# A change to a kernel

A Trainium2 kernel in raw Bass. Each change is traced through the code before it is run; then its result is given, and at the end why.

## The inputs

From the reference program:

~~~python
D_MODEL = 1024
BATCH = 1
SEQ = 512
DEPTH = 1
DEC_BATCH = 8
DEC_SEQ = 16
PAST_LEN = 1024
CHUNK = 64
GLA_BLOCK = 16
EPS = 1e-6
SSD_HEADS = 16
SSD_HEAD_DIM = 64
SSD_INNER = SSD_HEADS * SSD_HEAD_DIM
SSD_GROUPS = 2
SSD_STATE = 128
SSD_CONV = 4
SSD_CONV_DIM = SSD_INNER + 2 * SSD_GROUPS * SSD_STATE
GLA_HEADS = 4
GLA_DK = 128
GLA_DV = 256
GLA_RANK = 16
GLA_TAU = 16.0
ML_HEADS = 4
ML_DK = 256
ML_DV = 256
ML_INNER = ML_HEADS * ML_DV
FFN_HIDDEN = -(-8 * D_MODEL // (3 * 256)) * 256
IN_SPLITS = (SSD_INNER, SSD_CONV_DIM, SSD_HEADS,
             GLA_HEADS * GLA_DK, GLA_HEADS * GLA_DK, GLA_HEADS * GLA_DV,
             GLA_HEADS * GLA_DV, GLA_RANK,
             ML_HEADS * ML_DK, ML_HEADS * ML_DK, ML_INNER,
             ML_HEADS, ML_HEADS, ML_INNER,
             3 * D_MODEL)
IN_DIM = sum(IN_SPLITS)
kernel_name = 'gated_parallel_ssd_gla_mlstm_stream_step'
~~~

The reference program's inputs, by name, type and shape:

~~~text
x_prompt: float32 [1, 512, 1024]
x_sample: float32 [8, 16, 1024]
c_prompt: float32 [1, 1024]
c_sample: float32 [8, 1024]
state_ssd_conv: float32 [1, 8, 3, 1536]
state_ssd: float32 [1, 8, 16, 64, 128]
state_gla: float32 [1, 8, 4, 128, 256]
state_mlstm_c: float32 [1, 8, 4, 256, 256]
state_mlstm_n: float32 [1, 8, 4, 256]
state_mlstm_m: float32 [1, 8, 4]
w_ada: float32 [1, 1024, 6144]
b_ada: float32 [1, 6144]
g_pre_mix: float32 [1, 1024]
g_post_mix: float32 [1, 1024]
g_pre_ffn: float32 [1, 1024]
g_post_ffn: float32 [1, 1024]
w_in: float32 [1, 1024, 12840]
ssd_conv_w: float32 [1, 4, 1536]
ssd_conv_b: float32 [1, 1536]
ssd_dt_bias: float32 [1, 16]
ssd_a_log: float32 [1, 16]
ssd_d: float32 [1, 16]
ssd_norm: float32 [1, 1024]
gla_w_gate: float32 [1, 16, 512]
gla_b_gate: float32 [1, 512]
gla_norm: float32 [1, 1024]
ml_b_i: float32 [1, 4]
ml_b_f: float32 [1, 4]
ml_b_o: float32 [1, 1024]
ml_norm: float32 [1, 1024]
b_branch: float32 [1, 3072]
w_br_ssd: float32 [1, 1024, 1024]
w_br_gla: float32 [1, 1024, 1024]
w_br_ml: float32 [1, 1024, 1024]
w_out: float32 [1, 1024, 1024]
w_ffn_gate: float32 [1, 1024, 2816]
w_ffn_up: float32 [1, 1024, 2816]
w_ffn_down: float32 [1, 2816, 1024]
~~~

## The kernel

This version passes the check below. Parts that the changes do not touch are left out, as marked.

~~~python
from contextlib import ExitStack
import numpy as np
import concourse.bass as bass
from concourse import mybir
F32 = mybir.dt.float32
F32R = mybir.dt.float32r
BF16 = mybir.dt.bfloat16
ALU = mybir.AluOpType
ACT = mybir.ActivationFunctionType
AX = mybir.AxisListType.X
P = 128
D = 1024
KT = D // P
SEQ, DEC_B, DEC_S = 512, 8, 16
T = SEQ + DEC_B * DEC_S
NT = T // P
NPT = SEQ // P
HALF = T // 2
NSTREAM = 1 + DEC_B
# ... lines 20 to 27 left out
CB = 512
# ... lines 29 to 54 left out
        same = seg[:, None] == seg[None, :]
# ... lines 56 to 78 left out
    def sem(self, name):
        if name not in self.sems:
            self.sems[name] = self.stack.enter_context(self.nc.semaphore(self.tag + name))
        return self.sems[name]
# ... lines 83 to 97 left out
def over(ap, axis, n):
    ap = ap.unsqueeze(axis)
    shape = list(ap.shape)
    shape[axis] = n
    return ap.to_broadcast(shape)
def rows_of(ap, n):
    return ap.partition_broadcast(n)
ADA_FIRST = 2 * D // CB
ADA_ALL = 6 * D // CB
QUADS = 4
QW = QUADS * CB
def ada_product(nc, acc, c_t, w, k):
    for j in range(QUADS):
        last = nc.tensor.matmul(acc[j * 32:(j + 1) * 32, :], c_t[:, k, :], w[:, j * CB:(j + 1) * CB],
                                start=(k == 0), stop=(k == KT - 1))
    return last
# ... lines 114 to 119 left out
        self.nc, self.stack, self.tag, self.all, self.shared, self.own = nc, stack, tag, sems, shared, {}
        self.single = single
    def sem(self, name):
        if self.shared is None or name in self.single:
            return self.all.sem(self.tag + name)
        if name not in self.own:
            self.own[name] = self.shared.take()
        return self.own[name]
# ... lines 128 to 137 left out
class Stage:
    PREV = ()
# ... lines 140 to 143 left out
    def end(self, eng):
        eng.drain().then_inc(self.m.sem("finished"), 1)
CW = 256
WINO_BANK = (0, 1, 4, 2, 3, 0, 3)
class Chunk:
    def __init__(self, kind, how, pieces, dst=0, units=None):
        self.kind, self.how, self.pieces, self.dst = kind, how, pieces, dst
        self.n_units = units or (4 if kind == "CM" else NT)
class Projection:
# ... lines 153 to 158 stand in the diff
        E = m.sem
        self.raw = m.sb("raw", [P, 2, KT, CW])
        self.hi = m.sb("hi", [P, 2, KT, CW], F32R)
        self.lo = m.sb("lo", [P, 2, KT, CW], F32R)
        self.acc = m.ps("acc", [P, 2, 512])
        self.tm_out = m.sb("tm_out", [P, self.RING, CW])
        self.cm_out = m.sb("cm_out", [P, self.RING, HALF])
# ... lines 166 to 171 stand in the diff
        self.tabulate()
    def how(self, u):
        return self.chunks[self.units[u][0]].how
    def tabulate(self):
        U, N = len(self.units), len(self.chunks)
        self.first, self.final = [None] * N, [None] * N
        self.ring, self.nth, self.bank, self.rank = [], [], [], []
        seen, tm, cm, used = {}, 0, 0, [0] * 8
        for u, (n, x) in enumerate(self.units):
# ... lines 181 to 183 left out
            self.nth.append(seen.get(how, 0))
            seen[how] = self.nth[-1] + 1
# ... lines 186 to 194 stand in the diff
        u_out = self.first[self.first_of("out")]
        self.blocks, self.free_at, held, at = {}, {}, [None] * 8, None
        for n, c in enumerate(self.chunks):
# ... lines 198 to 240 left out
        self.index = {job: k for k, job in enumerate([(0, 0), (0, 1)] + [job for sp in self.splits for job in sp])}
# ... lines 242 to 245 left out
    def buffers(self, n):
        s = self.slot[n]
        if s >= 2:
            c = slice((s - 2) * CW, (s - 1) * CW)
            own = self.merge.yt[0]
            return self.raw_x[:, s - 2], own[0][:, :, c], own[1][:, :, c]
        return self.raw[:, s], self.hi[:, s], self.lo[:, s]
    def load(self, sp, n):
        s = self.slot[n]
        before = [k for k in range(n) if self.slot[k] == s]
# ... lines 256 to 264 left out
    def split_hi(self, act, n, q):
        if self.chunks[n].how in ("wino", "down"):
            return self.block_hi(act, n, q)
        raw, hi, _ = self.buffers(n)
# ... lines 269 to 276 left out
        self.nc.scalar.activation(hi[:, k, 0:w], raw[:, k, 0:w], ACT.Copy).then_inc(self.hi_done, 1)
    def split_lo(self, dve, n, q):
        if self.chunks[n].how in ("wino", "down"):
            return self.block_lo(dve, n, q)
        raw, hi, lo = self.buffers(n)
        w, k = self.width(n), slice(4 * q, 4 * q + 4)
        dve.wait_ge(self.hi_done, self.index[n, q] + 1)
        self.nc.vector.tensor_tensor(lo[:, k, 0:w], raw[:, k, 0:w], hi[:, k, 0:w].bitcast(F32), ALU.subtract
                                     ).then_inc(self.lo_done, 1)
# ... lines 286 to 294 left out
        own = self.blocks[n, q]
        flat = part[:].rearrange("p s k c -> p (s k c)")[:, own[0] * 512:(own[-1] + 1) * 512]
        return flat if self.chunks[n].how == "down" else flat.rearrange("p (k c) -> p k c", k=4)
    def block_hi(self, act, n, q):
# ... lines 299 to 303 left out
        self.nc.scalar.activation(self.block(self.hi, n, q), self.block_source(n, q), ACT.Copy).then_inc(self.hi_done, 1)
    def block_lo(self, dve, n, q):
        if self.chunks[n].how == "wino":
            self.ffn.sum(dve, n, q)
        dve.wait_ge(self.hi_done, self.index[n, q] + 1)
        self.nc.vector.tensor_tensor(self.block(self.lo, n, q), self.block_source(n, q),
                                     self.block(self.hi, n, q).bitcast(F32), ALU.subtract).then_inc(self.lo_done, 1)
    def out(self, u):
        b = self.bank[u]
        return self.acc[:, b] if b < 2 else self.mx[:, b - 2]
    def unit_out(self, n, x):
        return self.out(self.first[n] + x)[:, 0:HALF]
    def multiply(self, pe, u):
# ... lines 317 to 319 left out
        hi, lo = self.buffers(n)[1:] if c.how not in ("wino", "down") else (None, None)
        if c.how == "wino":
            pe.wait_ge(self.lo_done, self.index[n, x] + 1)
        elif u == self.first[n]:
            pe.wait_ge(self.lo_done, self.index[n, self.last_job[n]] + 1)
        if self.rank[u]:
            pe.wait_ge(self.read[self.bank[u]], self.rank[u])
# ... lines 327 to 330 left out
        ahi, alo = self.acts(c)
# ... lines 332 to 335 left out
        elif c.how == "up":
            self.norm.ready(pe, x)
        if c.kind == "CM":
# ... lines 339 to 347 stand in the diff
        else:
            tok = slice(x * P, (x + 1) * P)
            out = self.out(u)[:, 0:CW]
            for k in range(KT):
                nc.tensor.matmul(out, ahi[:, k, tok], lo[:, k], start=(k == 0), stop=False)
# ... lines 353 to 360 left out
    def evicted(self, eng, u):
        eng.wait_ge(self.read[self.bank[u]], self.rank[u] + 1)
    def act_unit(self, act, u):
# ... lines 364 to 369 left out
            self.act_late(act, u - 1)
        if u >= 2:
# ... lines 372 to 378 stand in the diff
            self.ring_free(act, u)
            if c.how == "copy_cm":
                nc.scalar.activation(out, acc[:, 0:HALF], ACT.Copy).then_inc(read, 1)
# ... lines 382 to 385 left out
        elif c.how in ("copy_tm", "silu_tm"):
# ... lines 387 to 389 left out
            if c.how == "copy_tm":
                nc.scalar.activation(out, acc[:, 0:CW], ACT.Copy).then_inc(read, 1)
            else:
                nc.scalar.activation(out, acc[:, 0:CW], ACT.Tanh, scale=0.5).then_inc(self.tanh_done, 1)
# ... lines 394 to 408 left out
    def act_late(self, act, u):
        how = self.how(u)
        if how == "bias_tm":
            out = self.tm_out[:, self.ring[u] % self.RING, :]
            self.evicted(act, u)
            self.nc.scalar.activation(out, out, ACT.Tanh, scale=0.5).then_inc(self.biased, 1)
# ... lines 415 to 424 left out
        if c.how in self.CM:
# ... lines 426 to 430 left out
        elif c.how in self.TM:
# ... lines 432 to 436 left out
    def dve_unit(self, dve, u):
        nc = self.nc
        n, x = self.units[u]
# ... lines 440 to 446 stand in the diff
            nc.vector.scalar_tensor_tensor(out, out, 1.0, acc[:, 0:CW], ALU.add, ALU.mult).then_inc(read, 1)
        elif c.how == "bias_tm":
# ... lines 449 to 470 left out
        if u and c.how not in ("wino", "down", "merge"):
            self.dve_late(dve, u - 1)
    def dve_late(self, dve, u):
        how = self.how(u)
# ... lines 475 to 498 left out
    def take_early(self, act, u):
        n, x = self.units[u]
        act.wait_ge(self.acc_full, u + 1)
        self.conv.take(act, self.chunks[n].dst + x // 2, x % 2, self.out(u), self.read[self.bank[u]])
    def warm_load(self, sp, n):
        self.load(sp, n)
# ... lines 505 to 513 stand in the diff
        r = self.ring[u]
        eng.wait_ge(self.cm_stored[r % self.RING], 16 * (r // self.RING + 1))
# ... lines 516 to 522 stand in the diff
        self.hi, self.lo, self.c_t, self.table, self.masks, self.table_src = *acts, c_t, table, masks, table_src
        self.c_all, self.x_rows, self.b_ada, self.mods, self.negs = c_all, x_rows, b_ada, mods, negs
        self.w_k = w_ada[0].rearrange("(k p) n -> p k n", p=P)
        self.x, self.xt = x, xt
        self.w = m.sb("w", [P, KT, QW])
        self.c_rows, self.c_silu = m.sb("c_rows", [NSTREAM, D]), m.sb("c_silu", [NSTREAM, D])
        self.junk = m.sb("junk", [P, D])
        self.bias, self.rows = m.sb("bias", [P, CB]), m.sb("rows", [P, CB])
        self.stat = m.sb("stat", [P, NT, 3])
# ... lines 532 to 539 stand in the diff
            sp.dma_start(self.c_rows[s:NSTREAM if s else 1, :], self.c_all[s]).then_inc(E("c_in"), 16)
# ... lines 541 to 553 stand in the diff
    def act_start(self, act):
        E, nc = self.m.sem, self.nc
        self.conv.load_rows(act)
        act.wait_ge(E("c_in"), 32)
        nc.scalar.activation(self.c_silu[:], self.c_rows[:], ACT.Silu).then_inc(E("silu"), 1)
        for t in range(NT + 1):
# ... lines 560 to 563 left out
            if t:
                for q in range(2):
                    act.wait_ge(E("tr"), 2 * (t - 1) + q + 1)
                    nc.scalar.activation(self.xt[:, 4 * q:4 * q + 4, (t - 1) * P:t * P],
                                         self.mx[:, 2 * ((t - 1) % 2) + q, :].rearrange("p (k c) -> p k c", k=4), ACT.Copy
# ... lines 569 to 586 stand in the diff
        nc.gpsimd.memset(self.power[:], -0.5)
        pool.drain()
        for t in range(NT):
            pool.wait_ge(E("squared"), t + 1)
# ... lines 591 to 596 stand in the diff
        nc.vector.memset(self.c_t[:], 0.0)
        dve.drain()
        dve.wait_ge(E("ct_tr"), 1)
        nc.vector.tensor_copy(self.c_t[:, :, 0:NSTREAM], self.ct_ps).then_inc(E("c_t"), 1)
        for t in range(NT):
            dve.wait_ge(E("rstd"), t + 1)
# ... lines 603 to 637 stand in the diff
        nc.vector.tensor_copy(self.masks[:, 0, :], self.ident)
        nc.vector.tensor_copy(self.masks[:, 1:, :], self.negs)
    @property
    def ct_ps(self):
        return self.proj.acc[:, 0, 0:KT * NSTREAM].rearrange("p (k s) -> p k s", k=KT)
    def pe_start(self, pe):
        E, nc = self.m.sem, self.nc
# ... lines 645 to 650 left out
        for t in range(NT):
            pe.wait_ge(E("xs"), t + 1)
            for q in range(2):
                if t >= 2:
                    pe.wait_ge(E("turned"), 2 * (t - 2) + q + 1)
                for k in range(4):
                    last = nc.tensor.transpose(self.mx[:, 2 * (t % 2) + q, k * P:(k + 1) * P],
                                               self.x[:, t, (4 * q + k) * P:(4 * q + k + 1) * P], self.ident)
                last.then_inc(E("tr"), 1)
# ... lines 660 to 682 stand in the diff
    NR = NH + 5
    STEPS = [("conv", c) for c in range(XBC // P + 2)]
    def __init__(self, nc, m, consts, mx, keep, br_rows, sources, outs, early_rows, keep_cols):
        self.nc, self.m, self.ident, self.mx = nc, m, consts("ident"), mx
        self.sources, self.outs, self.br_rows = sources, outs, br_rows
        self.x_tm, self.b_tm, self.bc_cm, self.br_bias, self.norm_cols, self.g_cols, self.pre_cols = keep
        NC, NH, NR = self.NC, self.NH, self.NR
        self.rows, self.bias_rows = early_rows[0:NR, 0:XBC], early_rows[0:8 * KT, XBC:XBC + P]
        self.cols = keep_cols
        self.raw_p = m.sb("raw_p", [P, 2, HIST + SEQ])
        self.raw_s = m.sb("raw_s", [P, 2, DEC_B, HIST + DEC_S])
        self.sums = m.sb("sums", [P, 2, T])
        self.conv = m.sb("conv", [P, 2, T])
# ... lines 696 to 698 left out
        E = m.sem
        self.rows_in, self.cols_tr, self.cols_ready = E("rows_in"), E("cols_tr"), E("cols_ready")
        self.summed, self.silu_done, self.tok_tr, self.tok_read = E("summed"), E("silu_done"), E("tok_tr"), E("tok_read")
        self.tail_read, self.taken, self.out_stored = E("tail_read"), E("taken"), E("out_stored")
    def bank(self, c):
# ... lines 704 to 713 left out
    def pe_start(self, pe):
# ... lines 715 to 718 left out
        self.nc.tensor.transpose(self.mx[:, 5, 384:384 + 8 * KT], self.bias_rows, self.ident[0:8 * KT, 0:8 * KT]
                                 ).then_inc(self.cols_tr, 1)
# ... lines 721 to 723 left out
    def dve_cols(self, dve):
        nc = self.nc
        dve.wait_ge(self.cols_tr, 1)
# ... lines 727 to 730 left out
        nc.vector.tensor_copy(self.cols[:], self.mx[:, 5, 0:self.NC * self.NR].rearrange(
            "p (c r) -> p c r", c=self.NC)).then_inc(self.cols_ready, 1)
        dve.wait_ge(self.cols_ready, 1)
    def take(self, act, c, half, acc, read):
        nc, s = self.nc, c % 2
        if half == 0:
            if c >= 2:
                act.wait_ge(self.summed, c - 1)
            nc.scalar.activation(self.raw_p[:, s, HIST:HIST + HALF], acc[:, 0:HALF], ACT.Copy).then_inc(read, 1)
# ... lines 740 to 742 left out
        nc.scalar.activation(self.raw_s[:, s, :, HIST:], acc[:, cut:HALF].rearrange("p (b t) -> p b t", b=DEC_B),
                             ACT.Copy).then_inc(read, 1)
        act.drain().then_inc(self.taken, 1)
    def dve(self, dve, step):
# ... lines 747 to 750 left out
        raw_p, raw_s, sums, tail = self.raw_p, self.raw_s, self.sums, self.tail
        col = self.cols[:, c, :]
# ... lines 753 to 783 left out
        at = self.bank(c) * 512
# ... lines 785 to 794 left out
        at = self.bank(c) * 512
# ... lines 796 to 814 left out
    def over(self, eng):
        eng.wait_ge(self.tok_read, self.NC)
        eng.wait_ge(self.out_stored, 32)
class Ssd(Stage):
# ... lines 819 to 828 left out
        self.nc, self.m, self.consts, self.masks, self.mx = nc, m, consts, masks, mx
# ... lines 830 to 836 left out
        self.xdt, self.xt, self.xd = m.sb("xdt", [P, D]), m.sb("xt", [P, D]), m.sb("xd", [P, D])
# ... lines 838 to 851 left out
        rows = lambda ap: ap.rearrange("(c a) (g j h) q n -> a g c (h q) j n", a=2, g=G, h=2)
# ... lines 853 to 859 left out
    def half(self, ap, g):
        return ap[:, g * 512:(g + 1) * 512]
    def over(self, eng):
        E = self.m.sem
        eng.wait_ge(E("y_out0"), 16 * 3)
        eng.wait_ge(E("y_out1"), 16 * 2)
        eng.wait_ge(E("st_out"), 16)
        for s in range(2):
            eng.wait_ge(E("s_out%d" % s), 128)
# ... lines 869 to 873 left out
        E = self.m.sem
# ... lines 875 to 880 left out
        E, kind = self.m.sem, step[0]
# ... lines 882 to 912 left out
        E, nc = self.m.sem, self.nc
# ... lines 914 to 924 left out
        E, i, g = self.m.sem, gi // 2, gi % 2
# ... lines 926 to 930 left out
        E, nc, sm, kind = self.m.sem, self.nc, self.sm, step[0]
# ... lines 932 to 951 left out
        elif kind in ("a", "b"):
# ... lines 953 to 979 left out
        E, i = self.m.sem, qi // 4
# ... lines 981 to 983 left out
        for part, da in enumerate((self.da_hi[:].bitcast(F32), self.da_lo[:])):
# ... lines 985 to 987 left out
        E = self.m.sem
# ... lines 989 to 994 left out
        part = self.w[:, g, 4 * half:4 * half + 4, :]
# ... lines 996 to 998 left out
        E, i, g = self.m.sem, gi // 2, gi % 2
# ... lines 1000 to 1003 left out
        E, i, g = self.m.sem, gi // 2, gi % 2
# ... lines 1005 to 1012 left out
        E, i, g = self.m.sem, gi // 2, gi % 2
# ... lines 1014 to 1018 left out
        E, i, g = self.m.sem, gi // 2, gi % 2
# ... lines 1020 to 1025 left out
        E = self.m.sem
# ... lines 1027 to 1031 left out
    def dve(self, dve, step):
        E, nc, sm, kind = self.m.sem, self.nc, self.sm, step[0]
# ... lines 1034 to 1103 left out
        elif kind == "turn":
            own = lambda ap, a: ap.rearrange("p (c a t) -> p c a t", c=4, a=2)[:, :, a, :]
            tok = slice(self.LAST * P, NT * P)
# ... lines 1107 to 1130 left out
        E, nc, sq = self.m.sem, self.nc, self.sq[:, i % 2]
# ... lines 1132 to 1136 left out
        E, kind = self.m.sem, step[0]
# ... lines 1138 to 1142 left out
        E, nc = self.m.sem, self.nc
# ... lines 1144 to 1148 left out
        nc.tensor.matmul(out, self.masks("ident"), over(self.masks("negst" + late), 1, 4), start=True, stop=False)
        if qi >= 2:
            pe.wait_ge(E("w"), qi)
        for part in range(2):
# ... lines 1153 to 1155 left out
        E, i, g = self.m.sem, gi // 2, gi % 2
# ... lines 1157 to 1167 left out
    def pe(self, pe, step):
        E, nc, sm, kind = self.m.sem, self.nc, self.sm, step[0]
        H, cut, mx = self.H, NPT * self.H, self.mx
# ... lines 1171 to 1187 left out
        elif kind == "a":
            _, i, g = step
            gi, tok = 2 * i + g, slice(i * P, (i + 1) * P)
# ... lines 1191 to 1263 left out
class Gla(Stage):
    H, V, W, LAST = GLA_H, GLA_V, GLA_H * P, NT - 1
# ... lines 1266 to 1271 left out
    def __init__(self, nc, m, consts, mx, small_cm, pt, pm, w_gate, b_gate, state_in, state_prompt, state_sample, y_out,
                 landed, gr_landed):
        self.nc, self.m, self.consts, self.mx, self.small_cm = nc, m, consts, mx, small_cm
        self.pm, self.w_gate, self.b_gate, self.y_out, self.landed = pm, w_gate, b_gate, y_out, landed
        self.gr_landed = gr_landed
        H, V, W = self.H, self.V, self.W
# ... lines 1278 to 1292 left out
        rows = lambda ap: ap.rearrange("(c a) h k v -> a h k c v", a=2)
# ... lines 1294 to 1301 left out
    def out(self, h):
        return self.mx[:, 4 + h // 2, (h % 2) * self.V:(h % 2 + 1) * self.V]
# ... lines 1304 to 1309 left out
    def over(self, eng):
        E = self.m.sem
        eng.wait_ge(E("y_out"), 16 * NT)
        eng.wait_ge(E("st_out"), 16)
        for s in range(self.SB):
            eng.wait_ge(E("s_out%d" % s), 32)
    def load(self, sp, i):
        E, s, tok = self.m.sem, i % 2, slice(i * P, (i + 1) * P)
# ... lines 1318 to 1322 left out
        E, s, tok = self.m.sem, i % 2, slice(i * P, (i + 1) * P)
# ... lines 1324 to 1332 left out
        E = self.m.sem
# ... lines 1334 to 1336 left out
        E, kind = self.m.sem, step[0]
# ... lines 1338 to 1373 left out
        E = self.m.sem
# ... lines 1375 to 1381 left out
        E, nc, kind = self.m.sem, self.nc, step[0]
# ... lines 1383 to 1420 left out
        E, nc, sq = self.m.sem, self.nc, self.sq
# ... lines 1422 to 1426 left out
        E, nc, kind, W = self.m.sem, self.nc, step[0], self.W
# ... lines 1428 to 1456 left out
        E, nc, n = self.m.sem, self.nc, self.NL[i]
# ... lines 1458 to 1477 left out
        E, nc, n = self.m.sem, self.nc, self.NL[i]
# ... lines 1479 to 1489 left out
        E = self.m.sem
# ... lines 1491 to 1501 left out
        E, nc, kind, H = self.m.sem, self.nc, step[0], self.H
# ... lines 1503 to 1562 left out
        E, nc, kind, H, V = self.m.sem, self.nc, step[0], self.H, self.V
# ... lines 1564 to 1590 left out
    def pe_tile(self, pe, i, t):
        E, nc, n, H = self.m.sem, self.nc, self.NL[i], self.H
        qk, v, ident = self.qk[:, i % 2], self.v[:, i % 2], self.consts("ident")
# ... lines 1594 to 1648 left out
class Mlstm(Stage):
# ... lines 1650 to 1652 left out
    G, F, MI, WI, EM, WT, DC, DEN, REC = range(9)
# ... lines 1654 to 1662 left out
        self.nc, self.m, self.consts, self.masks, self.mx, self.small_tm = nc, m, consts, masks, mx, small_tm
# ... lines 1664 to 1687 left out
        rows = lambda ap: ap.rearrange("(c e) h (a p) k -> e h c p a k", e=2, p=P)
        self.c_rows, self.c_new_rows = rows(c_in), rows(out_sample[0])
    def over(self, eng):
        E = self.m.sem
        eng.wait_ge(E("y_out"), 16 * NT)
        eng.wait_ge(E("pc_out"), 16 * self.H)
        eng.wait_ge(E("p_out"), 16 * (self.H + 3))
        for s in range(3):
            eng.wait_ge(E("c_out%d" % s), 64 * ((self.NI - s + 2) // 3))
    def load(self, sp, i):
        E, s, tok = self.m.sem, i % 2, slice(i * P, (i + 1) * P)
# ... lines 1699 to 1702 left out
        E = self.m.sem
# ... lines 1704 to 1716 left out
        E = self.m.sem
# ... lines 1718 to 1720 left out
        E, kind, H = self.m.sem, step[0], self.H
# ... lines 1722 to 1770 left out
    def act_squares(self, act, i):
        E = self.m.sem
# ... lines 1773 to 1775 left out
        for h in range(self.H):
            self.nc.scalar.activation(self.junk[:, h], self.y[:, h * self.V:(h + 1) * self.V], ACT.Square,
                                      scale=self.sm[:, i % 2, self.REC, h:h + 1], accum_out=self.sq[:, 0, h:h + 1])
        act.drain().then_inc(E("squared"), 1)
    def act(self, act, step):
        E, nc, kind, H = self.m.sem, self.nc, step[0], self.H
# ... lines 1782 to 1790 left out
        elif kind == "wts":
# ... lines 1792 to 1799 left out
            for h in range(H):
                last = nc.scalar.activation(self.w[:, h, :], self.mx[:, 1, h * P:(h + 1) * P], ACT.Exp,
                                            bias=self.u[:, i, h:h + 1])
# ... lines 1803 to 1844 left out
        E, nc, sq = self.m.sem, self.nc, self.sq
# ... lines 1846 to 1858 left out
        E, nc, sm = self.m.sem, self.nc, self.sm[:, i % 2]
# ... lines 1860 to 1874 left out
        E = self.m.sem
# ... lines 1876 to 1885 left out
        E, nc, kind, H = self.m.sem, self.nc, step[0], self.H
# ... lines 1887 to 2001 left out
        self.nc.tensor.matmul(out, self.masks("ident"), over(self.masks(mask + late), 1, self.H), start=True, stop=False)
        for h in range(self.H):
            last = self.nc.tensor.matmul(out[:, h * P:(h + 1) * P], over(k[:, h], 1, P), self.consts("ident"),
                                         start=False, stop=(h == self.H - 1))
        return last
    def pe(self, pe, step):
        E, nc, kind, H, mx = self.m.sem, self.nc, step[0], self.H, self.mx
        ident = self.consts("ident")
# ... lines 2010 to 2145 left out
class AdaRest(Stage):
# ... lines 2147 to 2149 left out
    def __init__(self, nc, m, consts, mx, c_t, w_ada, b_ada, mod, mod_cols, g_cols, more):
        self.mx, self.ident, self.mod_cols, self.g_cols = mx, consts("ident"), mod_cols, g_cols
        self.nc, self.m, self.c_t, self.mod, self.acc = nc, m, c_t, mod, mx[:, 5, :]
        self.w_k = w_ada[0].rearrange("(k p) n -> p k n", p=P)
        self.b_src = b_ada[0, ADA_FIRST * CB:]
        self.w = m.sb("w", [P, self.NB, QW])
        self.rows = m.sb("rows", [P, self.NG, CB])
        self.w_in = [m.sem("in0"), m.sem("in1")] + more
        self.b_in, self.product, self.row_done, self.stored = (m.sem("b_in"), m.sem("product"), m.sem("row_done"),
                                                               m.sem("stored"))
# ... lines 2160 to 2166 stand in the diff
        c = ADA_FIRST * CB + (n // KT) * QW
        sp.dma_start(self.w[:, n % self.NB], self.w_k[:, n % KT, c:c + QW]).then_inc(self.w_in[n % self.NB], 16)
    def sp(self, sp, step):
        if step[0] == "cols":
            return
        n = step[1]
        if n == 0:
            for g in range(self.NG):
                for j in range(QUADS):
                    c = (g * QUADS + j) * CB
                    sp.dma_start(self.rows[j * 32:(j + 1) * 32, g, :], rows_of(self.b_src[c:c + CB], 32)
                                 ).then_inc(self.b_in, 16)
# ... lines 2179 to 2182 left out
        if n + 1 == self.NG * KT:
            sp.wait_ge(self.row_done, self.NG)
            for g in range(self.NG):
                for j in range(QUADS):
                    c = (ADA_FIRST + g * QUADS + j) * CB
                    sp.dma_start(self.mod[:, c:c + CB], self.rows[j * 32:j * 32 + NSTREAM, g, :]).then_inc(self.stored, 16)
# ... lines 2189 to 2191 left out
        at = D + part * D + k * P
        return at // QW, (at % QW) // CB, at % CB
    def pe(self, pe, step):
        if step[0] == "cols":
            pe.wait_ge(self.row_done, self.NG)
            for part in range(2):
                if part:
                    pe.wait_ge(self.m.sem("cols_tr"), 1)
# ... lines 2200 to 2204 left out
                pe.drain().then_inc(self.m.sem("cols_tr"), 1)
            return
        n = step[1]
        pe.wait_ge(self.w_in[n % self.NB], 16 * (n // self.NB + 1))
        if n == KT:
            pe.wait_ge(self.row_done, 1)
        ada_product(self.nc, self.acc, self.c_t, self.w[:, n % self.NB], n % KT).then_inc(self.product, 1)
    def dve(self, dve, step):
        if step[0] == "cols":
            dve.wait_ge(self.m.sem("cols_tr"), 2)
            for h in range(2):
                k, cols = slice(4 * h, 4 * h + 4), self.turned(h)[:, :, :, 0:NSTREAM]
# ... lines 2217 to 2221 left out
        if n % KT == KT - 1:
            g = n // KT
            dve.wait_ge(self.b_in, 16 * QUADS * self.NG)
            dve.wait_ge(self.product, KT * (g + 1))
# ... lines 2226 to 2231 left out
class Small(Stage):
    STEPS = [("small", 0)]
    def __init__(self, nc, m, consts, mx, small_cm, small_tm, last_unit, proj):
        self.nc, self.m, self.mx, self.ident = nc, m, mx, consts("ident")
        self.small_cm, self.small_tm, self.last_unit, self.proj = small_cm, small_tm, last_unit, proj
    def over(self, eng):
# ... lines 2238 to 2244 stand in the diff
        last.then_inc(self.m.sem("tr"), 1)
    def dve(self, dve, step):
# ... lines 2247 to 2254 left out
class Merge(Stage):
# ... lines 2256 to 2258 left out
        self.nc, self.m, self.mx, self.ident = nc, m, mx, consts("ident")
        self.ys, self.gt, self.norm_cols, self.proj, self.first = ys, gt, norm_cols, proj, first
# ... lines 2261 to 2270 left out
    def over(self, eng):
        pass
# ... lines 2273 to 2310 left out
    def act(self, act, step):
# ... lines 2312 to 2316 left out
        for k in range(KT):
            last = self.nc.scalar.activation(self.yt[i][0][:, k, t * P:(t + 1) * P],
                                             self.mx[:, 2 * (n % 2) + k // 4, (k % 4) * P:(k % 4 + 1) * P], ACT.Copy,
                                             scale=self.norm_cols[:, i * KT + k:i * KT + k + 1])
# ... lines 2321 to 2335 left out
    def ready(self, pe, nth):
        i, c = nth // 16, nth % 16
        if c < 2:
            pe.wait_ge(self.m.sem("yt_lo"), i * NT + (3 if c == 0 else NT))
# ... lines 2340 to 2357 left out
    def split_hi(self, act, nth):
        E = self.m.sem
        hi, _, src = self.split(nth)
# ... lines 2361 to 2363 left out
    def split_lo(self, dve, nth):
        E = self.m.sem
        hi, lo, src = self.split(nth)
        dve.wait_ge(E("m_hi"), nth - 32 + 1)
        self.nc.vector.tensor_tensor(lo, src, hi.bitcast(F32), ALU.subtract).then_inc(E("m_lo"), 1)
class Norm(Stage):
# ... lines 2370 to 2386 left out
    def over(self, eng):
        pass
# ... lines 2389 to 2448 left out
    def dve(self, dve, step):
# ... lines 2450 to 2468 left out
        elif kind == "turn":
# ... lines 2470 to 2473 left out
            wide = lambda part, q: self.mod_cols[:, part, 4 * q:4 * q + 4, s].unsqueeze(3).to_broadcast([P, 4, n, P // n])
# ... lines 2475 to 2498 left out
    def ready(self, pe, x):
        pe.wait_ge(self.m.sem("lo"), 2 * 3 if x // 2 == 0 else 2 * NT)
class Ffn(Stage):
    NG = FF // P
    STEPS = [("turned", k) for k in range(5)] + [("start", 0), ("rows", 0), ("x1", 0)] + [("last", t) for t in range(NT)]
    FIRST = 3
    P1, U, V, W, G0, G1, F0, F1 = range(8)
    HELD = 3
# ... lines 2507 to 2520 left out
    def over(self, eng):
        pass
# ... lines 2523 to 2549 left out
    def product(self, k, n, x):
        return self.f[:, k % 2] if self.proj.chunks[n].how == "up" else self.temps[:, self.F1 if x // 2 else self.F0]
# ... lines 2552 to 2560 left out
    def split_lo(self, dve, k, n, x):
        E = self.m.sem
        dve.wait_ge(E("f_hi"), k + 1)
        self.nc.vector.tensor_tensor(self.place(1, n, x), self.product(k, n, x), self.place(0, n, x).bitcast(F32),
                                     ALU.subtract).then_inc(E("f_lo"), 1)
# ... lines 2566 to 2583 left out
    def multiply_quarter(self, pe, n, x, out, acc_full):
# ... lines 2585 to 2587 left out
        if x in (1, 0, 5):
            ks, tok = (slice(4, 8), slice(0, HALF)) if x == 0 else (slice(0, 4), slice(0, HALF)) if x == 1 else \
                (slice(4, 8), second)
            ahi, alo = hi[:, ks, tok], lo[:, ks, tok]
        else:
            part = {2: 0, 4: 2, 6: 1, 3: 3}[x]
            pe.wait_ge(self.m.sem("t_lo"), part + 1)
            ahi, alo = self.t_hi[:, part], self.t_lo[:, part]
# ... lines 2596 to 2616 left out
    def dve_quarter(self, dve, u, n, x, acc, read):
        E, nc, proj, w = self.m.sem, self.nc, self.proj, self.proj.chunks[n].dst - self.FIRST
        bank, free = lambda q: proj.unit_out(n, q), lambda q: proj.read[WINO_BANK[q]]
# ... lines 2620 to 2646 left out
    def multiply(self, pe, nth, n, x, out, acc_full):
# ... lines 2648 to 2650 left out
        tok, col = slice(t * P, (t + 1) * P), slice(c * CB, (c + 1) * CB)
# ... lines 2652 to 2717 left out
    def act(self, act, step):
# ... lines 2719 to 2724 left out
        for c in range(2):
            col = slice(c * CB, (c + 1) * CB)
# ... lines 2727 to 2742 left out
    def dve(self, dve, step):
# ... lines 2744 to 2753 left out
        for c in range(2):
            col = slice(c * CB, (c + 1) * CB)
# ... lines 2756 to 2764 left out
    def sp_tile(self, sp, t):
        E = self.m.sem
        for c in range(2):
            col = slice(c * CB, (c + 1) * CB)
# ... lines 2769 to 2786 left out
def layer(nc, products, consts, masks, act_hi, act_lo, proj, a, outs, c_t, mod, scratch, shared, x_rows, y_rows):
    pt, pm, gt, ys = scratch
    small_cm, small_tm, br_bias, norm_cols, g_cols, mod_cols, pre_cols, mods, table, x, xt, early_rows = shared
# ... lines 2790 to 2803 left out
    with ExitStack() as keep:
# ... lines 2805 to 2810 left out
        with ExitStack() as own:
            conv = Convolution(nc, area(own, "cv_", early), consts, mx, (x_tm, b_tm, bc_cm, br_bias, norm_cols, g_cols, pre_cols),
# ... lines 2813 to 3064 left out
def kernel(**inputs):
# ... lines 3066 to 3073 left out
    args["table"] = nc.dram_tensor("in_table", (P, CONST_ALL + (len(MASKS) - 1) * P), F32, kind="ExternalInput").ap()
# ... lines 3075 to 3078 left out
~~~

## The check

Each version is built for the chip and then run in the instruction-level simulator with its race detector on. The run must end, and the outputs must be finite and agree with the reference within bounds. A version can fail by a data race, a semaphore race, a deadlock, NaN or inf, wrong values, a read of memory that it has not written, or a refusal by the build. The simulator fills memory that was never written with NaN and refuses most reads of bytes that still belong to an earlier tile.

## Change 1, to the kernel above

~~~diff
--- before.py
+++ after.py
@@ -153,6 +153,7 @@
     RING = 4
     TM = ("copy_tm", "silu_tm", "bias_tm")
     CM = ("copy_cm", "gate_cm")
+    OPENING = (2, 3)
     def __init__(self, nc, m, chunks, order, pt, pm, gt):
         self.nc, self.m, self.chunks, self.units = nc, m, chunks, order
         self.pt, self.pm, self.gt = pt, pm, gt
@@ -166,6 +167,7 @@
         self.hi_done, self.lo_done, self.acc_full = E("hi_done"), E("lo_done"), E("acc_full")
         self.loaded = [E("loaded%d" % s) for s in range(4)]
         self.read = [E("read%d" % b) for b in range(2)]
+        self.opening_read = E("opening_read")
         self.tanh_done, self.biased = E("tanh_done"), E("biased")
         self.tm_stored = [E("tm_stored%d" % r) for r in range(self.RING)]
         self.cm_stored = [E("cm_stored%d" % r) for r in range(self.RING)]
@@ -186,9 +188,10 @@
             self.ring.append(cm if how in self.CM else tm if how in self.TM else None)
             cm, tm = cm + (how in self.CM), tm + (how in self.TM)
             b = WINO_BANK[x] if how == "wino" else u % 2 if how != "down" else 5 + x if x < 3 else (x - 3) % 4
+            b = 2 + u if u in self.OPENING else b
             self.bank.append(b)
             self.rank.append(used[b])
-            used[b] += how != "down" or x >= Ffn.HELD
+            used[b] += (how != "down" or x >= Ffn.HELD) and u not in self.OPENING
         self.tm, self.cm = tm, cm
         self.slot, self.load_count, counts, std = [], [], [0] * 4, []
         self.splits, self.loads = [[] for _ in range(U)], [[] for _ in range(U)]
@@ -339,9 +342,9 @@
             half, j = (x // 2, x % 2) if c.how == "up" else (x % 2, x // 2)
             tok, col = slice(half * HALF, (half + 1) * HALF), slice(j * P, (j + 1) * P)
             out = self.out(u)[:, 0:HALF]
-            for k in range(KT):
+            for k in range(4 if n == 0 else 0, KT):
                 if n == 0:
-                    self.head.ready(pe, u, x, k)
+                    self.head.ready(pe, x, k)
                 nc.tensor.matmul(out, lo[:, k, col], ahi[:, k, tok], start=(k == 0), stop=False)
                 nc.tensor.matmul(out, hi[:, k, col], alo[:, k, tok], start=False, stop=False)
                 last = nc.tensor.matmul(out, hi[:, k, col], ahi[:, k, tok], start=False, stop=(k == KT - 1))
@@ -372,7 +375,7 @@
             self.act_store(act, u - 2)
             if self.units[u - 2][1] == 6 and self.how(u - 2) == "wino":
                 self.ffn.split_hi(act, 2 * self.chunks[self.units[u - 2][0]].dst + 1, self.units[u - 2][0], 2)
-        acc, read = self.out(u), self.read[self.bank[u]]
+        acc, read = self.out(u), self.opening_read if u in self.OPENING else self.read[self.bank[u]]
         if c.how in self.CM:
             out = self.cm_out[:, self.ring[u] % self.RING, :]
             act.wait_ge(self.acc_full, u + 1)
@@ -440,7 +443,7 @@
         c = self.chunks[n]
         for k, q in self.splits[u]:
             self.split_lo(dve, k, q)
-        acc, read = self.out(u), self.read[self.bank[u]]
+        acc, read = self.out(u), self.opening_read if u in self.OPENING else self.read[self.bank[u]]
         if c.how == "silu_tm":
             out = self.tm_out[:, self.ring[u] % self.RING, :]
             dve.wait_ge(self.tanh_done, self.nth[u] + 1)
@@ -505,9 +508,23 @@
     def warm_hi(self, act):
         for q in range(2):
             self.split_hi(act, 0, q)
-    def warm_lo(self, dve):
-        for q in range(2):
-            self.split_lo(dve, 0, q)
+    def warm_lo(self, dve, q):
+        self.split_lo(dve, 0, q)
+    def first_half(self, pe, u):
+        nc = self.nc
+        n, x = self.units[u]
+        hi, lo = self.buffers(n)[1:]
+        ahi, alo = self.acts(self.chunks[n])
+        half, j = x % 2, x // 2
+        tok, col = slice(half * HALF, (half + 1) * HALF), slice(j * P, (j + 1) * P)
+        out = self.out(u)[:, 0:HALF]
+        if u == 0:
+            pe.wait_ge(self.lo_done, self.index[n, 0] + 1)
+        for k in range(4):
+            self.head.ready(pe, x, k)
+            nc.tensor.matmul(out, lo[:, k, col], ahi[:, k, tok], start=(k == 0), stop=False)
+            nc.tensor.matmul(out, hi[:, k, col], alo[:, k, tok], start=False, stop=False)
+            nc.tensor.matmul(out, hi[:, k, col], ahi[:, k, tok], start=False, stop=False)
     def warm_prime(self, dve):
         pass
     def store_landed(self, eng, u):
@@ -516,7 +533,7 @@
     def first_of(self, how):
         return [n for n, c in enumerate(self.chunks) if c.how == how][0]
 class Head(Stage):
-    ORDER = [(0, k) for k in range(KT)] + [(2, 0)] + [(1, k) for k in range(KT)]
+    ORDER = [[(0, 4 * h + k) for k in range(4)] + [(2, h)] + [(1, 4 * h + k) for k in range(4)] for h in range(2)]
     def __init__(self, nc, m, consts, mx, proj, conv, acts, c_t, table, masks, table_src, c_all, x_rows, w_ada, b_ada,
                  mods, negs, x, xt):
         self.nc, self.m, self.mx, self.ident, self.proj, self.conv = nc, m, mx, consts("ident"), proj, conv
@@ -532,8 +549,10 @@
         self.power = m.sb("power", [P, 1])
     def over(self, eng):
         pass
-    def w_in(self, k):
-        return self.m.sem("w_in%d" % k)
+    def w_in(self, h, k):
+        return self.m.sem("w_in%d" % (4 * h + k // 2))
+    def half(self, w, h):
+        return w.rearrange("p (a h c) -> p a h c", a=2, h=2)[:, :, h]
     def sp_start(self, sp):
         E = self.m.sem
         for s in range(2):
@@ -541,13 +560,15 @@
         sp.dma_start(self.table[:, 0:P], self.table_src[:, 0:P]).then_inc(E("ident_in"), 16)
         for t in range(NT):
             sp.dma_start(self.x[:, t], self.x_rows(t)).then_inc(E("x_in%d" % t), 16)
-        for k in range(KT):
-            sp.dma_start(self.w[:, k], self.w_k[:, k, 0:QW]).then_inc(self.w_in(k), 16)
-            if k == 1:
-                for j in range(QUADS):
-                    sp.dma_start(self.bias[j * 32:(j + 1) * 32, :], rows_of(self.b_ada[0, j * CB:(j + 1) * CB], 32)
-                                 ).then_inc(E("b_in"), 16)
         self.proj.load(sp, 0)
+        for h in range(2):
+            for k in range(KT):
+                sp.dma_start(self.half(self.w[:, k], h), self.half(self.w_k[:, k, 0:QW], h)).then_inc(self.w_in(h, k), 16)
+                if h == 0 and k == 1:
+                    for g in range(QUADS):
+                        c = g % 2 * D + g // 2 * CB
+                        sp.dma_start(self.bias[g * 32:(g + 1) * 32, :], rows_of(self.b_ada[0, c:c + CB], 32)
+                                     ).then_inc(E("b_in"), 16)
         self.proj.load(sp, 1)
         sp.dma_start(self.table[:, P:], self.table_src[:, P:CONST_ALL]).then_inc(E("table_in"), 16)
         sp.dma_start(self.negs, self.table_src[:, CONST_ALL:].rearrange("p (j c) -> p j c", c=P)).then_inc(E("table_in"), 16)
@@ -569,18 +590,20 @@
                                          ).then_inc(E("turned"), 1)
         self.proj.warm_hi(act)
         act.drain()
-        act.wait_ge(E("cols"), 1)
-        for part, k in self.ORDER:
-            if part == 2:
-                act.wait_ge(E("moved"), 1)
-                last = nc.scalar.activation(self.hi[:, :, SEQ:T], self.xt[:, :, SEQ:T], ACT.Copy)
-            else:
-                at = (slice(None), k, slice(0, HALF) if part == 0 else slice(HALF, SEQ))
-                last = nc.scalar.activation(self.hi[at], self.xt[at], ACT.Identity, bias=self.mods[:, 0, k, 0:1],
-                                            scale=self.mods[:, 1, k, 0:1])
-            last.then_inc(E("hi"), 1)
-            if (part, k) in ((0, KT - 1), (1, 2)):
-                self.proj.take_early(act, 1 if part else 0)
+        for h in range(2):
+            act.wait_ge(E("cols"), h + 1)
+            for part, k in self.ORDER[h]:
+                if part == 2:
+                    act.wait_ge(E("moved"), h + 1)
+                    at = (slice(None), slice(4 * h, 4 * h + 4), slice(SEQ, T))
+                    last = nc.scalar.activation(self.hi[at], self.xt[at], ACT.Copy)
+                else:
+                    at = (slice(None), k, slice(0, HALF) if part == 0 else slice(HALF, SEQ))
+                    last = nc.scalar.activation(self.hi[at], self.xt[at], ACT.Identity, bias=self.mods[:, 0, k, 0:1],
+                                                scale=self.mods[:, 1, k, 0:1])
+                last.then_inc(E("hi"), 1)
+        for u in range(2):
+            self.proj.take_early(act, u)
         self.end(act)
     def pool_start(self, pool):
         E, nc, stat = self.m.sem, self.nc, self.stat
@@ -591,6 +614,14 @@
             nc.gpsimd.tensor_scalar(stat[:, t, 1:2], stat[:, t, 0:1], 1.0 / D, EPS, ALU.mult, ALU.add)
             pool.drain()
             nc.gpsimd.tensor_tensor(stat[:, t, 2:3], stat[:, t, 1:2], self.power[:], ALU.pow).then_inc(E("rstd"), 1)
+        for h in range(2):
+            k = slice(4 * h, 4 * h + 4)
+            own = self.xt[:, k, SEQ:T].rearrange("p k (b s) -> p k b s", b=DEC_B)
+            wide = lambda part: self.mods[:, part, k, 1:NSTREAM].unsqueeze(3).to_broadcast([P, 4, DEC_B, DEC_S])
+            pool.wait_ge(E("cols"), h + 1)
+            nc.gpsimd.tensor_tensor(own, own, wide(1), ALU.mult)
+            pool.drain()
+            nc.gpsimd.tensor_tensor(own, own, wide(0), ALU.add).then_inc(E("moved"), 1)
         self.end(pool)
     def dve_start(self, dve):
         E, nc = self.m.sem, self.nc
@@ -603,35 +634,33 @@
             nc.vector.tensor_scalar(self.x[:, t], self.x[:, t], self.stat[:, t, 2:3], None, ALU.mult).then_inc(E("xs"), 1)
         self.conv.dve_cols(dve)
         dve.wait_ge(E("b_in"), 16 * QUADS)
-        dve.wait_ge(E("product"), 1)
-        nc.vector.tensor_tensor(self.rows[:], self.proj.acc[:, 1], self.bias[:], ALU.add).then_inc(E("rows"), 1)
-        dve.wait_ge(E("cols_tr"), 1)
-        for j in range(QUADS):
-            part, k = j // 2, slice(4 * (j % 2), 4 * (j % 2) + 4)
-            cols = self.mx[:, j, 0:4 * 32].rearrange("p (k s) -> p k s", k=4)[:, :, 0:NSTREAM]
-            if part == 0:
-                nc.vector.tensor_copy(self.mods[:, 0, k], cols)
-            else:
-                nc.vector.scalar_tensor_tensor(self.mods[:, 1, k], cols, 1.0, over(self.conv.pre_cols[:, k], 2, NSTREAM),
-                                               ALU.add, ALU.mult)
-        dve.drain().then_inc(E("cols"), 1)
-        self.proj.warm_lo(dve)
-        own = self.xt[:, :, SEQ:T].rearrange("p k (b s) -> p k b s", b=DEC_B)
-        wide = lambda part: self.mods[:, part, :, 1:NSTREAM].unsqueeze(3).to_broadcast([P, KT, DEC_B, DEC_S])
-        for n, (part, k) in enumerate(self.ORDER):
-            if part == 2:
-                nc.vector.tensor_tensor(own, own, wide(1), ALU.mult)
-                dve.drain()
-                nc.vector.tensor_tensor(own, own, wide(0), ALU.add).then_inc(E("moved"), 1)
-            dve.wait_ge(E("hi"), n + 1)
-            if part == 2:
-                at = (slice(None), slice(None), slice(SEQ, T))
-            else:
-                at = (slice(None), k, slice(0, HALF) if part == 0 else slice(HALF, SEQ))
-                nc.vector.tensor_scalar(self.xt[at], self.xt[at], self.mods[:, 1, k, 0:1], self.mods[:, 0, k, 0:1],
-                                        ALU.mult, ALU.add)
-                dve.drain()
-            nc.vector.tensor_tensor(self.lo[at], self.xt[at], self.hi[at].bitcast(F32), ALU.subtract).then_inc(E("lo"), 1)
+        for h in range(2):
+            if h:
+                self.proj.warm_lo(dve, 1)
+            own = slice(64 * h, 64 * h + 64)
+            dve.wait_ge(E("product"), h + 1)
+            nc.vector.tensor_tensor(self.rows[own], self.mx[own, 4 + h, :], self.bias[own], ALU.add).then_inc(E("rows"), 1)
+            if h == 0:
+                self.proj.warm_lo(dve, 0)
+            dve.wait_ge(E("cols_tr"), h + 1)
+            k = slice(4 * h, 4 * h + 4)
+            shift, scale = (self.mx[:, part, h * P:(h + 1) * P].rearrange("p (k s) -> p k s", k=4)[:, :, 0:NSTREAM]
+                            for part in range(2))
+            nc.vector.tensor_copy(self.mods[:, 0, k], shift)
+            nc.vector.scalar_tensor_tensor(self.mods[:, 1, k], scale, 1.0, over(self.conv.pre_cols[:, k], 2, NSTREAM),
+                                           ALU.add, ALU.mult)
+            dve.drain().then_inc(E("cols"), 1)
+            for n, (part, k) in enumerate(self.ORDER[h]):
+                dve.wait_ge(E("hi"), len(self.ORDER[0]) * h + n + 1)
+                if part == 2:
+                    at = (slice(None), slice(4 * h, 4 * h + 4), slice(SEQ, T))
+                else:
+                    at = (slice(None), k, slice(0, HALF) if part == 0 else slice(HALF, SEQ))
+                    nc.vector.tensor_scalar(self.xt[at], self.xt[at], self.mods[:, 1, k, 0:1], self.mods[:, 0, k, 0:1],
+                                            ALU.mult, ALU.add)
+                    dve.drain()
+                nc.vector.tensor_tensor(self.lo[at], self.xt[at], self.hi[at].bitcast(F32), ALU.subtract
+                                        ).then_inc(E("lo"), 1)
         self.conv.dve_start(dve)
         self.end(dve)
         dve.wait_ge(E("table_in"), 32)
@@ -660,23 +689,37 @@
         self.conv.pe_start(pe)
         pe.wait_ge(E("c_t"), 1)
         for k in range(KT):
-            pe.wait_ge(self.w_in(k), 16)
-            last = ada_product(nc, self.proj.acc[:, 1], self.c_t, self.w[:, k], k)
-        last.then_inc(E("product"), 1)
-        pe.wait_ge(E("rows"), 1)
+            self.product(pe, 0, k)
         pe.wait_ge(E("turned"), 2 * NT)
-        for j in range(QUADS):
-            rows = slice(32 * j, 32 * j + 32)
+        self.columns(pe, 0)
+        pe.wait_ge(self.conv.cols_ready, 1)
+        for u, ks in enumerate(((0, 1), (2, 3), (4, 5), (6, 7))):
+            for k in ks:
+                self.product(pe, 1, k)
+            if u == QUADS - 1:
+                self.columns(pe, 1)
+            self.proj.first_half(pe, u)
+        self.end(pe)
+    def product(self, pe, h, k):
+        pe.wait_ge(self.w_in(h, k), 32)
+        for part in range(2):
+            g, c = 2 * h + part, part * D + h * CB
+            last = self.nc.tensor.matmul(self.mx[32 * g:32 * g + 32, 4 + h, :], self.c_t[:, k, :], self.w[:, k, c:c + CB],
+                                         start=(k == 0), stop=(k == KT - 1))
+        if k == KT - 1:
+            last.then_inc(self.m.sem("product"), 1)
+    def columns(self, pe, h):
+        pe.wait_ge(self.m.sem("rows"), h + 1)
+        for part in range(2):
+            g = 2 * h + part
+            rows = slice(32 * g, 32 * g + 32)
             for k in range(4):
-                last = nc.tensor.transpose(self.mx[:, j, k * 32:(k + 1) * 32], self.rows[rows, k * P:(k + 1) * P],
-                                           self.ident[rows, rows])
-        pe.drain().then_inc(E("cols_tr"), 1)
-        self.end(pe)
-    def ready(self, pe, u, x, k):
-        if x == 0:
-            pe.wait_ge(self.m.sem("lo"), k + 1)
-        elif u == 2:
-            pe.wait_ge(self.m.sem("lo"), KT + 1 + k + 1)
+                self.nc.tensor.transpose(self.mx[:, part, (4 * h + k) * 32:(4 * h + k + 1) * 32],
+                                         self.rows[rows, k * P:(k + 1) * P], self.ident[rows, rows])
+        pe.drain().then_inc(self.m.sem("cols_tr"), 1)
+    def ready(self, pe, x, k):
+        if x < 2:
+            pe.wait_ge(self.m.sem("lo"), len(self.ORDER[0]) * (k // 4) + 5 * x + k % 4 + 1)
 class Convolution(Stage):
     NC = XBC // P
     NH = DEC_B * HIST
@@ -2160,7 +2203,7 @@
     def over(self, eng):
         eng.wait_ge(self.stored, 16 * QUADS * self.NG)
     def begin(self, eng):
-        eng.wait_ge(self.PREV[0].m.sem("cols_tr"), 1)
+        eng.wait_ge(self.PREV[0].m.sem("cols_tr"), 2)
     def load(self, sp, n):
         if n >= self.NB:
             sp.wait_ge(self.product, n - self.NB + 1)
@@ -2238,7 +2281,7 @@
         pass
     def pe(self, pe, step):
         for u in (self.last_unit - 1, self.last_unit):
-            pe.wait_ge(self.proj.read[u % 2], u // 2 + 1)
+            self.proj.evicted(pe, u)
         for t in range(NT):
             last = self.nc.tensor.transpose(self.mx[:, 0, t * SMALL:(t + 1) * SMALL],
                                             self.small_cm[:, t * P:(t + 1) * P], self.ident[0:SMALL, 0:SMALL])
~~~

### Trace

1. Hunks in order.
- `OPENING = (2, 3)` and semaphore `opening_read` are added.
- `tabulate`: units 2 and 3 take bank index 4 and 5, which `out` maps to `mx[:, 2]` and `mx[:, 3]`. They add nothing to `used`.
- `multiply`: chunk 0 runs k = 4..7 only; `ready` loses `u`.
- `act_unit`, `dve_unit`: `read` is `opening_read` for units 2 and 3.
- `first_half` runs k = 0..3 of units 0..3. `warm_lo` takes one q.
- `ORDER` becomes two lists of 9. `w_in(h, k)` pairs two DMAs per semaphore.
- `sp_start`: `load(sp, 0)` moves first; `w` loads in column halves; bias groups are permuted.
- `act_start`, `dve_start`: loop over h; `take_early` moves to the end; the sample modulation moves to `pool_start`.
- `pe_start`: `product` writes `mx[:, 4 + h]`, `columns` writes `mx[:, 0:2]`, `first_half` is interleaved.
- `AdaRest.begin` waits `cols_tr` 2; `Small.pe` uses `evicted`.

2. Weight loads. `w_in(h, k)` is `w_in(4h + k//2)`: k = 0, 1 share `w_in0`, and k = 6, 7 at h = 1 share `w_in7`. `product` waits 32, the sum of both DMAs, so only full completion meets it. QW = 2048; `half` with a = 2, h = 2 gives c = 512, columns h·512 and 1024 + h·512. `product` reads `c = part * D + h * CB`, the same columns. Bias `c = g % 2 * D + g // 2 * CB` gives 0, 1024, 512, 1536 for g = 0..3, matching g = 2h + part.

3. `product` accumulation. h = 0 writes partitions 0..31 and 32..63 of `mx[:, 4]`; h = 1 writes 64..95 and 96..127 of `mx[:, 5]`. Two groups with `start` share a bank. The Trainium skill, PSUM — Partial Sum Buffer, states that the first matmul clears bits only over its bank and the quadrants it writes, so the groups are independent. The interleaved `first_half` groups sit in `acc[:, 0]`, `acc[:, 1]`, `mx[:, 2]`, `mx[:, 3]`, one bank each.

4. Is `mx[:, 5]` still read by `dve_cols` when h = 1 writes it? `pe.wait_ge(self.conv.cols_ready, 1)` stands before the loop; the printed copy increments it. Lines 727 to 730 are left out.

5. Are `mx[:, 0..3]` free of the `xt` transposes? `pe.wait_ge(E("turned"), 2 * NT)` precedes `columns(pe, 0)` and every `first_half`. `acc[:, 0]` holds `ct_ps`; `pe.wait_ge(E("c_t"), 1)` follows its copy.

6. `columns(pe, 1)` writes columns 128..255 of `mx[:, 0]` and `mx[:, 1]`, banks that DVE read for h = 0. It waits `rows` 2, incremented after the `dve.drain()` of h = 0, so the bank has no reader. DVE reads `h * P:(h + 1) * P` after `cols_tr` h + 1. Operands `rows[own]`, `bias[own]`, `mx[own]` all start at 64h.

7. `ready` by hand. `lo` increments per h: 1..4 for (0, k), 5 for (2, h), 6..9 for (1, k). x = 0, k = 0 waits 1; x = 1, k = 0 waits 6, which covers the sample part at 5; x = 1, k = 3 waits 9; x = 0, k = 4 waits 10; x = 1, k = 7 waits 18, the total. x = 0 uses tokens 0..319, x = 1 tokens 320..639, as half = x % 2. The units with x = 2 and x = 3 follow the waits of x = 0 and x = 1 respectively on the same PE queue.

8. Deadlock in the head? `first_half(0)` needs `lo_done` 1, from `warm_lo(dve, 0)`, issued after `rows` 1, which needs `product` 1, not `product` 2. `lo` 1..9 need `cols` 1, `hi` and `moved` 1, none dependent on h = 1. DVE then waits `product` 2, given at u = 3 before `columns(pe, 1)`. ACT waits `acc_full` in `take_early` only after all 18 `hi` increments; `multiply` of units 0 and 1 needs `lo` 13 and `lo_done` 2. DVE calls `conv.dve_start` after `lo` 18. No cycle forms.

9. Pool block. It writes `xt[:, k, SEQ:T]` after `cols` h + 1, which chains through `cols_tr` to the PE wait on `turned` 10. `wide` is used in the trip that defines `k`. A `pool.drain()` separates the multiply and the add. All operands are in SBUF. ACT reads after `moved`; DVE reads after `hi` of that part. In-place DVE writes of `xt[at]` for parts 0 and 1 are disjoint from columns 512..639.

10. Ranks. Before: unit 2 had bank 0, rank 1. Now units 2 and 3 have banks 4 and 5, rank 0. Unit 4 has bank 0, rank 1, and waits `read[0]` 1, given by `take` of unit 0; unit 5 likewise on `read[1]`. The first later user of index 4 (wino, x = 2) has rank 0, as before. `Small.pe` needed `evicted` because bank counts are now one lower than `u // 2 + 1`.

11. Does the new `read` index `self.read[4]`? In `act_unit` the conditional binds to the second tuple element, so units 2 and 3 take `opening_read`. `multiply` indexes `read` only when rank is non-zero. If `evicted` were called for unit 2 or 3 it would wait `read[4]`; the printed callers are `act_late` for `bias_tm` and `Small.pe` for `last_unit`. The conv branch is left out.

12. `opening_read` is incremented, and no printed line waits on it. `mx[:, 2]` and `mx[:, 3]` hold live sums until ACT copies them in `take`. Who writes those banks next? `Convolution.bank` and its transposes are left out. Half 1 of `take` ends in `act.drain().then_inc(self.taken, 1)`, after both copies for that column block, so a writer chained to `taken` is ordered; the printed lines show no writer that is not. `AdaRest` uses `mx[:, 5]`, and `cols_tr` 2 lies behind `rows` 2, the last head read of that bank. `mx[:, 4]`, read at `rows` 1, has its later writers left out.

13. Accumulation across the split. `multiply` resumes at k = 4 with `start=False` onto bits set by `first_half`. Between the two, printed PE writes go only to `mx[:, 5]`, `mx[:, 0]`, `mx[:, 1]` and the other units' banks. `first_half` k = 0..3 reads split q = 0, which is `slice(0, 4)`. One extra semaphore is small growth.

14. Weighing. No printed line gives a certain fault. The riskiest new access is the use of `mx[:, 2]` and `mx[:, 3]` as accumulators: entry is closed by `pe.wait_ge(E("turned"), 2 * NT)`, exit depends on convolution lines that are left out. A PSUM race there is the possible failure; a pass is the forecast.

Verdict before the run: it passes the check (chance of passing: 66 in 100).

### Result

The version passed the check. It also gave the right result on a Trainium2 chip.

## Why change 1 passed

A near version failed with a data race:

~~~text
PsumBankConflict: PSUM bank conflict (core 0): PE WRITE(mx) and the earlier PE WRITE(mx) both use PSUM bank 2, partitions 0-31, and nothing orders them: the earlier instruction is PE instruction #81 and engine PE is only synchronized with PE instructions through #77. PSUM collision: two Tensor Engine matmuls from different row tiles (stationary operands at SBUF partitions 0 and 32, tiling mode 32x128) write the same PSUM bank quadrant (partitions 0-127 and 0-127) without ordering. The PE array runs different row tiles of one tiling mode concurrently; on trn2 this is NRT error 1004 (PSUM_COLLISION) at 4 or more fp32 columns per matmul and silently wrong sums at 1-2 columns.
[cut]
~~~

From that version to this one:

~~~diff
--- before.py
+++ after.py
@@ -645,7 +645,8 @@
             dve.wait_ge(E("cols_tr"), h + 1)
             k = slice(4 * h, 4 * h + 4)
-            cols = self.mx[:, h, 0:8 * 32].rearrange("p (a k s) -> p a k s", a=2, k=4)[:, :, :, 0:NSTREAM]
-            nc.vector.tensor_copy(self.mods[:, 0, k], cols[:, 0])
-            nc.vector.scalar_tensor_tensor(self.mods[:, 1, k], cols[:, 1], 1.0, over(self.conv.pre_cols[:, k], 2, NSTREAM),
+            shift, scale = (self.mx[:, part, h * P:(h + 1) * P].rearrange("p (k s) -> p k s", k=4)[:, :, 0:NSTREAM]
+                            for part in range(2))
+            nc.vector.tensor_copy(self.mods[:, 0, k], shift)
+            nc.vector.scalar_tensor_tensor(self.mods[:, 1, k], scale, 1.0, over(self.conv.pre_cols[:, k], 2, NSTREAM),
                                            ALU.add, ALU.mult)
             dve.drain().then_inc(E("cols"), 1)
@@ -714,5 +715,5 @@
             rows = slice(32 * g, 32 * g + 32)
             for k in range(4):
-                self.nc.tensor.transpose(self.mx[:, h, (4 * part + k) * 32:(4 * part + k + 1) * 32],
+                self.nc.tensor.transpose(self.mx[:, part, (4 * h + k) * 32:(4 * h + k + 1) * 32],
                                          self.rows[rows, k * P:(k + 1) * P], self.ident[rows, rows])
         pe.drain().then_inc(self.m.sem("cols_tr"), 1)
~~~

The change could most easily have broken in `columns`, which transposes two 32-partition groups of `rows` with no wait between them: g = 0, 1 (partitions 0 and 32) at h = 0, g = 2, 3 (64 and 96) at h = 1. These are different row tiles. The message states the rule: the PE array runs row tiles of one tiling mode concurrently, so two of them must not write one bank quadrant unordered. The Trainium skill, PSUM — Partial Sum Buffer, agrees and leaves that synchronization to software.

The near version wrote both groups to `self.mx[:, h, ...]`, so partitions 0 and 32 met in one bank. Its message names those two partitions and bank 2, likely `mx[:, 0]` behind the two banks of `acc`. This version writes `self.mx[:, part, ...]`: within one call each row tile has its own bank. Across calls `mx[:, 0]` takes g = 0 and later g = 2, and `pe.drain().then_inc(self.m.sem("cols_tr"), 1)` ends the first call before the second starts. The DVE read follows the new layout, `h * P:(h + 1) * P` of each bank. The replaced loop kept the rule through `self.mx[:, j, ...]`, one bank per group.

The trace in hindsight. The pass was forecast without testing the risk that the near version shows. Step 6 set down that `columns` writes `mx[:, 0]` and `mx[:, 1]`, but checked only PE against DVE; it never asked whether two row tiles share a bank. Step 14 ranked `mx[:, 2]` and `mx[:, 3]` riskiest instead. Step 11 is false in one detail: unit 3 has bank index 5, so `evicted` would index `read[5]` for it, not `read[4]`. Steps 4, 11 and 12 rested on left-out lines; step 12 assumed that units 2 and 3 are copied in `take`. The pass settles the doubts of step 12 for the check: the detector found no unordered writer of `mx[:, 2]`, `mx[:, 3]` or `mx[:, 4]`.

To carry over. When PE transposes or matmuls read 32-partition slices that start at different SBUF partitions and their PSUM targets are rearranged, check that row tiles of one tiling mode do not write one bank quadrant, or that a drain or semaphore wait stands between them; disjoint columns and PE queue order do not suffice.
